# A change to a kernel

A Trainium2 kernel in raw Bass. Each change is traced through the code before it is run; then its result is given, and at the end why.

## The inputs

From the reference program:

~~~python
D_MODEL = 1024
BATCH = 1
SEQ = 512
DEPTH = 2
MLSTM_HEADS = 4
MLSTM_QK_DIM = 64
MLSTM_V_DIM = 128
MLSTM_QK_W = MLSTM_HEADS * MLSTM_QK_DIM
MLSTM_W = MLSTM_HEADS * MLSTM_V_DIM
MLSTM_CHUNK = 128
QK_CONV = 4
FORGET_BIAS = 3.0
ATTN_HEADS = 8
ATTN_KV_HEADS = 2
ATTN_HEAD_DIM = 64
ATTN_W = ATTN_HEADS * ATTN_HEAD_DIM
ATTN_KV_W = ATTN_KV_HEADS * ATTN_HEAD_DIM
WINDOW = 128
ROPE_THETA = 10000.0
MIX_W = MLSTM_W + ATTN_W
SPLITS = (MLSTM_QK_W, MLSTM_QK_W, MLSTM_W, MLSTM_W, 2 * MLSTM_HEADS, ATTN_W, ATTN_KV_W, ATTN_KV_W)
IN_W = sum(SPLITS)
D_FF = 2816
FFN_CONV = 3
EPS = 1e-6
GRID_W = 64
CTX_LEN = 256
D_MIX = D_MODEL
HEAD_DIM = 64
POOL_GROUPS = 4
POOL_WINDOWS = (2, 4, 8, 16)
POOL_DIM = D_MIX // 4
POOL_GROUP_DIM = POOL_DIM // POOL_GROUPS
NA_HEADS = (D_MIX - POOL_DIM) // 2 // HEAD_DIM
NA_DIM = NA_HEADS * HEAD_DIM
NA_KH = 8
NA_KW = 16
RET_HEADS = (D_MIX - POOL_DIM - NA_DIM) // HEAD_DIM
RET_DIM = RET_HEADS * HEAD_DIM
RET_CHUNK = 128
CONV_W = 3
def setup_inputs(seed=0):
    out = dict(first_inputs(seed))
    for name, value in second_inputs(seed + 1).items():
        if name != "x":
            out[name + "_2"] = value
    return out
def setup_inputs(seed=0):
    import zlib
    import numpy as np
    out = dict(_drawn_inputs(seed))
    spreads = {}
    factors = {'attn_sinks': 2.714,
     'b_mod_2': 3.808,
     'norm1_g_2': 8.0,
     'pool_scale_2': 8.0,
     'na_rpb_2': 31.717,
     'ret_decay_fwd_2': 3.651,
     'ret_decay_bwd_2': 3.618,
     'ret_gn_g_2': 8.0,
     'norm2_g_2': 8.0,
     'conv_b_2': 8.0,
     'final_g_2': 8.083}
    for name, (base, spread) in spreads.items():
        noise = np.random.default_rng([zlib.crc32(name.encode()), seed]).standard_normal(out[name].shape)
        drawn = base * np.exp(spread * noise) if base else spread * noise
        out[name] = __import__('jax').numpy.asarray(drawn.astype(out[name].dtype))
    for name, factor in factors.items():
        out[name] = (out[name] * factor).astype(out[name].dtype)
    return out
~~~

## The kernel

This version passes the check below. Parts that the changes do not touch are left out, as marked.

~~~python
from contextlib import ExitStack
import numpy as np
import concourse.bass as bass
from concourse import mybir
F32 = mybir.dt.float32
F32R = mybir.dt.float32r
ALU = mybir.AluOpType
ACT = mybir.ActivationFunctionType
AX = mybir.AxisListType
P = 128
D = 1024
DC = D // P
SEQ = 512
# ... lines 14 to 19 left out
PAIR = 2 * P
MOD_TILES = 6 * D // P
GT1, Q1, K1, O1, V1, AQ1, AK1, AV1 = 0, 1, 3, 5, 9, 13, 17, 18
# ... lines 23 to 28 left out
GRID = 64
# ... lines 30 to 43 left out
C1_MASK, C1_COS, C1_SIN, C1_RP, C1_SELI, C1_SELF, C1_SELB = 0, 256, 768, 1280, 1408, 1536, 1664
# ... lines 45 to 63 left out
        self.sem = ctx.enter_context(nc.semaphore(name))
        self.base = 0
        self.n = 0
    def at(self, n):
        return n + self.base
# ... lines 69 to 71 left out
def later(n):
    return not isinstance(n, int) or n > 0
def at(i, n=1):
    return slice(i, i + n) if isinstance(i, int) else bass.ds(i, n)
def build(nc, a, out):
    ctx = ExitStack()
    with ctx:
# ... lines 79 to 90 left out
        X = sb("X", [P, DC, TOK])
# ... lines 92 to 112 left out
        U = [sb(f"U{s}", [P, SEQ], offset=o_tmp + (2 + 2 * s) * TOK * 4) for s in range(2)]
# ... lines 114 to 117 left out
        CST1 = sb("CST1", [P, C1_N])
        COND = sb("COND", [P, DC, 2 * P], offset=o_cst1)
        CS = sb("CS", [P, C_SMALL])
        IDENT, BLK, RROT = CS[:, 0:128], CS[:, 128:256], CS[:, 256:384]
        MODBUF = [sb(f"MODBUF{i}", [P, DC, P], offset=o_stage - (i + 1) * D * 4) for i in range(2)]
        MODBUF += [sb(f"MODBUF{2 + i}", [P, DC, P], offset=o_tmp + i * D * 4) for i in range(2)]
        ONES = sb("ONES", [P, P])
# ... lines 125 to 127 left out
        MEAN = sb("MEAN", [P, P])
# ... lines 129 to 135 left out
        Z1 = sb("Z1", [P, N1, SEQ], offset=o_big)
        GH = sb("GH", [P, HALF, TOK], F32R, offset=o_big)
        GL = sb("GL", [P, HALF, TOK], F32R, offset=o_big + HALF * TOK * 4)
# ... lines 139 to 141 left out
        PS = [ctx.enter_context(nc.psum_tensor(f"PS{i}", [P, 1024], F32)) for i in range(4)]
        sig = {}
        def S(name):
            if name not in sig:
                sig[name] = Signal(nc, ctx, name)
            return sig[name]
# ... lines 148 to 190 left out
        def idle(pe, n, bank):
            for _ in range(n):
                pe.matmul(PS[bank][:, 0:P], MEAN[:], MEAN[:], start=True, stop=True)
# ... lines 194 to 258 left out
        class HeadSquares:
            PAIRS = ((0, 1), (2, 3), (4, 5), (6, 7), (0, 2), (4, 6), (0, 4))
# ... lines 261 to 315 left out
        class MixHead(Head):
# ... lines 317 to 357 left out
            def begin(self, pe, seg):
                first = seg.tiles[0:3]
# ... lines 360 to 369 left out
        class RetentionHead(Head):
# ... lines 371 to 429 left out
            def begin(self, pe, seg):
                rs = ranges(self.tokens)
                first = seg.tiles[0:3]
# ... lines 433 to 519 left out
        class NormHead(Head):
# ... lines 521 to 532 left out
            def act(self, act):
                n = self.tokens
                self.before.wait_mean(act)
                if self.gain:
                    self.first.act(act)
                    act.wait_ge(ctx_in.sem, ctx_in.at(16))
                    for c in range(DC):
# ... lines 540 to 542 left out
                        act.activation(SQ[c % 2][:, 0:n], X[:, c, 0:n], ACT.Square).then_inc(xsq_done.sem, 1)
# ... lines 544 to 551 left out
            def dve(self, dve):
                if self.gain:
                    self.first.wait(dve)
# ... lines 555 to 562 left out
                def normed(c):
                    if c > 1:
                        dve.wait_ge(h_lo.sem, h_lo.at(self.h0 + c - 1))
                    for st, (t0, tn) in enumerate(rs):
                        ins = dve.scalar_tensor_tensor(
                            out=T1[c % 2][:, t0:t0 + tn], in0=X[:, c, t0:t0 + tn], scalar=self.scale(c, st),
                            in1=RSTD[:, t0:t0 + tn], op0=ALU.mult, op1=ALU.mult)
                    ins.then_inc(t_done.sem, 1)
# ... lines 571 to 580 left out
            def pe(self, pe):
                if self.gain:
                    self.first.wait_log(pe)
# ... lines 584 to 606 left out
        class Run:
            def __init__(self, parts, ring, opening=False):
# ... lines 609 to 614 left out
                for head, segments in parts:
                    head.run = self
                    head.plan(self)
                    for seg in segments:
                        seg.head, seg.tiles = head, []
                        accs = columns(seg.tokens)
                        if tiles and tiles[-1].seg.tokens != seg.tokens:
                            turns, changed = 0, len(tiles)
                        if seg.squares:
                            seg.sums = self.squares = Squares(self, seg.n)
                        for t in range(seg.n):
# ... lines 626 to 631 left out
                            for k0, k1 in zip(edges, edges[1:]):
                                u = len(self.units)
                                unit = Unit(u, u % ring, u // ring, tile, k0, k1)
# ... lines 635 to 664 left out
            def load(self, sp, u):
                unit = self.units[u]
# ... lines 667 to 669 left out
                sp.dma_start(STAGE[unit.slot][:, 0:(unit.k1 - unit.k0) * P],
                             seg.weights[seg.first + unit.tile.t][:, unit.k0 * P:unit.k1 * P]
                             ).then_inc(w_loaded[unit.slot].sem, 16)
            def split_high(self, act, u):
                unit = self.units[u]
                size = (unit.k1 - unit.k0) * P
                act.wait_ge(w_loaded[unit.slot].sem, w_loaded[unit.slot].at(16 * (unit.nth + 1)))
                act.activation(WH[unit.slot][:, 0:size], STAGE[unit.slot][:, 0:size], ACT.Copy).then_inc(w_hi.sem, 1)
            def split_low(self, dve, u):
                unit = self.units[u]
                size = (unit.k1 - unit.k0) * P
                dve.wait_ge(w_hi.sem, w_hi.at(u + 1))
                dve.tensor_tensor(WL[unit.slot][:, 0:size], STAGE[unit.slot][:, 0:size],
                                  WH[unit.slot][:, 0:size].bitcast(F32), ALU.subtract).then_inc(w_lo.sem, 1)
            def wait_acc(self, eng, tile):
                eng.wait_ge(unit_done.sem, unit_done.at(tile.units[-1].u + 1))
            def sync(self, sp):
                first = self.loaded
# ... lines 688 to 741 left out
            def act_out(self, act, tile):
                seg, t = tile.seg, tile.t
                n = seg.tokens
                if seg.kind == "hidden":
# ... lines 746 to 759 left out
                    if s == 1:
# ... lines 761 to 766 left out
                        act.activation(seg.gh[:, t // 2, 0:n], CV[:, 0:n], ACT.Copy).then_inc(g_hi.sem, 1)
# ... lines 768 to 776 left out
            def dve_out(self, dve, tile, split):
                seg, t = tile.seg, tile.t
                n = seg.tokens
                if seg.kind == "hidden":
                    s, p = t % 2, tile.hid // 2
                    buf = (CG, CV)[s]
                    if seg.late:
# ... lines 784 to 788 left out
                        src, last = U[s], filtered
                    else:
                        src, last = None, acc_free
                    dve.wait_ge(own_done.sem, own_done.at(tile.hid + 1))
                    for m, (k, shift) in enumerate(seg.others):
# ... lines 794 to 803 left out
                        ins.then_inc((tap_done if m == 0 else last).sem, 1)
                    if s == 1:
                        dve.wait_ge(silu_done.sem, silu_done.at(p + 1))
                        dve.wait_ge(last.sem, last.at((tile.flt if seg.late else tile.n) + 1))
# ... lines 808 to 814 left out
            def pe_chunk(self, pe, tile, k):
# ... lines 816 to 818 left out
                unit = tile.units[0] if k < tile.units[0].k1 else tile.units[1]
                if k == unit.k0:
                    pe.wait_ge(w_lo.sem, w_lo.at(unit.u + 1))
# ... lines 822 to 828 left out
            def tensor(self, pe):
# ... lines 830 to 832 left out
                for head, segments in self.parts:
                    head.pe(pe)
                    for i, seg in enumerate(segments):
                        first = seg.tiles[0:seg.together]
# ... lines 837 to 864 left out
            def scalar(self, act):
                for head, segments in self.parts:
                    head.act(act)
                    for i, seg in enumerate(segments):
                        tiles = seg.tiles
                        if i == 0 and head.late:
                            for u in tiles[0].splits:
                                self.split_high(act, u)
                            head.squares.wait_mean(act)
# ... lines 874 to 877 left out
                        for t, tile in enumerate(tiles):
# ... lines 879 to 885 left out
                            if any(product.n + 1 == 2 * MOD_N for product in tile.products):
                                act.activation(COND[:], X[:, :, SEQ:TOK], ACT.Copy).then_inc(cond_kept.sem, 1)
# ... lines 888 to 974 left out
        MXB = h1("MXB", [P, 4, SEQ])
        h1("ROWS_HI", [P, 8, SEQ])
        NUM = Z1[:, Q1:Q1 + 4, :]
        VT = h1("VT", [P, 4, SEQ])
        WT = [h1(f"WT{i}", [P, SEQ]) for i in range(2)]
# ... lines 980 to 986 stand in the diff
        PX = [b1(f"PX{i}", [P, 2, PAIR + 1]) for i in range(2)]
        PTT = [b1(f"PTT{i}", [P, 2, PAIR]) for i in range(2)]
        QK = b1("QK", [P, 4, SEQ])
        GT = SM[:, 0:16]
        qk_own, conv_done, qk_done = S("qk_own"), S("conv_done"), S("qk_done")
        head_ln, head_rstd, head_ps, hg_done, head_out = (
            S(n) for n in ("head_ln", "head_rstd", "head_ps", "hg_done", "head_out"))
        ROWS1 = [AQ1, AQ1 + 1, AQ1 + 2, AQ1 + 3, V1, V1 + 1, V1 + 2, V1 + 3]
        gate_ps, gate_in, exp1_done, ln_done = S("gate_ps"), S("gate_in"), S("exp1_done"), S("ln_done")
        abs_done, cum_done, g_done, m_done = S("abs_done"), S("cum_done"), S("g_done"), S("m_done")
        class MixPrep:
# ... lines 998 to 1013 left out
            def act(self, act, run, tile):
# ... lines 1015 to 1021 left out
                if 5 <= t < 9:
                    c = t - 5
                    act.wait_ge(conv_done.sem, conv_done.at(3 * c + 3))
                    act.activation(QK[:, c, :], QK[:, c, :], ACT.Silu).then_inc(qk_done.sem, 1)
                if t == 8:
                    act.wait_ge(gate_in.sem, gate_in.at(1))
                    act.activation(AB, XF, ACT.Abs).then_inc(abs_done.sem, 1)
                    act.wait_ge(abs_done.sem, abs_done.at(1))
                    act.activation(AB, AB, ACT.Exp, scale=-1.0).then_inc(exp1_done.sem, 1)
                    act.wait_ge(exp1_done.sem, exp1_done.at(1))
                    act.activation(AB, AB, ACT.Ln, bias=ONES[:, 0:1]).then_inc(ln_done.sem, 1)
# ... lines 1033 to 1037 left out
            def dve(self, dve, run, tile):
                VEC, t = self.vec, tile.t
                if 3 <= t < 7:
                    c = t - 3
                    dve.wait_ge(qk_own.sem, qk_own.at(c + 1))
                    for tap_ in range(3):
# ... lines 1044 to 1046 left out
                        dve.scalar_tensor_tensor(
                            out=QK[:, c, d:SEQ], in0=Z1[:, Q1 + c, 0:SEQ - d],
                            scalar=VEC[:, V1_CW + c * 4 + tap_:V1_CW + c * 4 + tap_ + 1],
                            in1=QK[:, c, d:SEQ], op0=ALU.mult, op1=ALU.add).then_inc(conv_done.sem, 1)
                if t == 7:
                    dve.wait_ge(gate_ps.sem, gate_ps.at(1))
                    dve.tensor_scalar(XF, PS[2][:, 0:SEQ], VEC[:, V1_GF:V1_GF + 1], None, ALU.add).then_inc(gate_in.sem, 1)
                    dve.wait_ge(gate_ps.sem, gate_ps.at(2))
                    dve.tensor_scalar(LI, PS[2][:, SEQ:], VEC[:, V1_GI:V1_GI + 1], None, ALU.add).then_inc(gate_in.sem, 1)
                if t == 8:
                    dve.wait_ge(gate_in.sem, gate_in.at(2))
                if t == 9:
# ... lines 1059 to 1065 left out
                    dve.tensor_tensor(GG, LI, CUM, ALU.subtract).then_inc(g_done.sem, 1)
                    dve.wait_ge(g_done.sem, g_done.at(1))
                    dve.tensor_tensor_scan(MX, GG, GG, 0.0, ALU.max, ALU.max).then_inc(m_done.sem, 1)
                    dve.wait_ge(m_done.sem, m_done.at(1))
                    dve.scalar_tensor_tensor(out=CUM, in0=CUM, scalar=-1.0, in1=MX, op0=ALU.mult, op1=ALU.subtract)
        def mix1(VEC, ahead):
            names = ("gt_ps", "gt_done", "mx_ps", "mx_free", "em_done", "t_ps", "t_free", "rot_ps", "sin_done", "cos_done",
                     "rope_done")
            gt_ps, gt_done, mx_ps, mx_free, em_done, t_ps, t_free, rot_ps, sin_done, cos_done, rope_done = (
                S(n) for n in names)
            s_ps, masked, sink_set, max_step, exp_done, norm_step, pt_ps, pt_done, pv_done, o_done = (
                S(n) for n in ("s_ps", "masked", "sink_set", "max_step", "exp_done", "norm_step", "pt_ps", "pt_done",
                               "pv_done", "o_done"))
# ... lines 1079 to 1102 stand in the diff
                return slice(32 * h, 32 * h + 32)
            with block() as b:
                @b.sync
                def _(sp):
                    ahead.loaded = 4
# ... lines 1108 to 1110 left out
                def _(pe):
                    def rotate(n):
                        if later(n - 1):
                            pe.wait_ge(rope_done.sem, rope_done.at(n - 1))
                        pe.matmul(SC_PS[:, n % 2, :], CST1[:, C1_RP:C1_RP + P], Z1[:, rope[n], :],
                                  start=True, stop=True).then_inc(rot_ps.sem, 1)
# ... lines 1117 to 1131 stand in the diff
                        for n in turned_at.get(s, ()):
                            turned_rows(n)
                        for n in rotated_at.get(s, ()):
                            rotate(n)
                    def scores(u):
                        j, n = divmod(u, NB)
                        if later(u):
# ... lines 1139 to 1141 left out
                        lo, k0 = (0, (n - 1) * P) if n else (P, 0)
                        for e in range(2):
                            ins = pe.matmul(SC_PS[:, e, lo:PAIR], Z1[half(e), AQ1 + j, n * P:n * P + P],
                                            Z1[half(e), AK1, k0:(n + 1) * P], start=True, stop=True)
                        ins.then_inc(s_ps.sem, 1)
# ... lines 1147 to 1153 stand in the diff
                            for e in range(2):
                                ins = pe.transpose(PT_PS[:, m, e, :], PX[u % 2][:, e, m * P:m * P + P], IDENT)
                        ins.then_inc(pt_ps.sem, 1)
                    def mixed(u):
# ... lines 1158 to 1230 stand in the diff
                                       bias=GT[:, 4 * i + h:4 * i + h + 1]).then_inc(w_exp.sem, 1)
                    def turned_rows(n):
# ... lines 1233 to 1239 stand in the diff
                        if later(u - 1):
                            act.wait_ge(pt_ps.sem, pt_ps.at(u - 1))
                        for e in range(2):
                            act.activation(PX[u % 2][:, e, lo:], PW[u % 2][:, e, lo:], ACT.Exp, bias=NMX[u % 2][:, e:e + 1],
                                           accum_out=SUMS[u % 2][:, e:e + 1]).then_inc(exp_done.sem, 1)
                    def turned(u):
                        m0 = 0 if u % NB else 1
                        act.wait_ge(pt_ps.sem, pt_ps.at(u + 1))
                        if later(u - 1):
                            act.wait_ge(pv_done.sem, pv_done.at(u - 1))
                        act.activation(PTT[u % 2][:, m0:, :], PS[1][:, m0 * PAIR:SEQ].rearrange("p (m q) -> p m q", q=PAIR),
# ... lines 1251 to 1263 stand in the diff
                    for n in turned_at[-1]:
                        turned_rows(n)
# ... lines 1266 to 1273 stand in the diff
                        for n in turned_at.get(s, ()):
                            turned_rows(n)
                        if s == 3:
# ... lines 1277 to 1284 stand in the diff
                            c = s - U + 3
                            act.wait_ge(o_done.sem, o_done.at(NB * (c + 1)))
                            ahead.first_head.copied(act, c)
                @b.gpsimd
                def _(pool):
                    def cosine(n):
                        pool.wait_ge(rot_ps.sem, rot_ps.at(n + 1))
                        pool.tensor_tensor(Z1[:, rope[n], :], Z1[:, rope[n], :], CST1[:, C1_COS:C1_COS + SEQ],
                                           ALU.mult).then_inc(cos_done.sem, 1)
                    def sinks(u):
                        j, n = divmod(u, NB)
                        if later(u - 1):
                            pool.wait_ge(exp_done.sem, exp_done.at(2 * u - 2))
                        sink = VEC[:, V1_SINK:V1_SINK + 8].rearrange("p (e j) -> p e j", e=2)
                        pool.tensor_copy(PW[u % 2][:, :, PAIR:PAIR + 1], sink[:, :, j:j + 1]).then_inc(sink_set.sem, 1)
# ... lines 1300 to 1312 left out
                def _(dve):
                    def rotated(n):
# ... lines 1315 to 1320 left out
                        dve.tensor_tensor(Z1[:, c, :], Z1[:, c, :], SC_PS[:, n % 2, :], ALU.add).then_inc(rope_done.sem, 1)
# ... lines 1322 to 1335 left out
                    def normed(u):
                        lo = 0 if u % NB else P
                        dve.wait_ge(exp_done.sem, exp_done.at(2 * u + 2))
                        dve.reciprocal(SUMS[u % 2], SUMS[u % 2]).then_inc(norm_step.sem, 1)
                        dve.wait_ge(norm_step.sem, norm_step.at(3 * u + 1))
                        for e in range(2):
                            dve.tensor_scalar(PX[u % 2][:, e, lo:PAIR], PX[u % 2][:, e, lo:PAIR], SUMS[u % 2][:, e:e + 1],
                                              None, ALU.mult).then_inc(norm_step.sem, 1)
                    def store_rows(u):
                        j, n = divmod(u, NB)
# ... lines 1346 to 1362 stand in the diff
                        dve.wait_ge(den2_done.sem, den2_done.at(2 * p + 2))
                        dve.tensor_tensor(DEN2[half(p), :], DEN2[half(p), :], EM2[half(p), :], ALU.max).then_inc(d_done.sem, 1)
                    def add_den(p):
                        dve.wait_ge(hms.sem, hms.at(2 * p + 2))
                        dve.wait_ge(d_done.sem, d_done.at(p + 1))
                        dve.tensor_tensor(MEAN2[half(p), :], DEN_PS[half(p), :], DEN2[half(p), :],
# ... lines 1369 to 1395 stand in the diff
                            ahead.first_head.low(dve, s - U + 2)
# ... lines 1397 to 1403 stand in the diff
        CR_REST = CR_N - CR_DP
        CR = sb("CR", [P, CR_REST], offset=o_h + 2 * DC * TOK * 4 - 4 * CR_REST)
        CRT = sb("CRT", [P, CR_DP], offset=o_cst1 + 2 * SEQ * 4)
        assert CR_DP <= C1_N - 2 * SEQ
        st = region(o_stage, 3 * 2 * D * 4)
# ... lines 1409 to 1411 left out
        BM = [sb(f"BM{i}", [P, 2 * PAIR], offset=o_slot[3] + i * 2 * PAIR * 4) for i in range(4)]
        bias_in, table_in = [S(f"bias_in{i}") for i in range(4)], S("table_in")
        def bias_load(sp, layer, n):
            c, k = divmod(n, 4)
# ... lines 1416 to 1500 left out
        def attention_and_retention(tokens, VEC, layer, ahead):
            kinds = 4 if tokens == SEQ else 6
            PAIRS = 3
            units = [(c, k) for c in range(PAIRS) for k in range(kinds)]
            U = len(units)
            NB = SEQ // P
            per = NB + (2 if tokens == TOK else 0)
            N = PAIRS * per
            R = PAIRS
# ... lines 1510 to 1517 left out
            s_ps, masked, max_step, exp_done, norm_step, pt_ps, pt_done, pv_done, o_done = (
# ... lines 1519 to 1525 left out
            ret_ps, p_done, ret_pv, y_done = (S(n) for n in ("ret_ps", "p_done", "ret_pv", "y_done"))
# ... lines 1527 to 1537 left out
            def half(e):
                return slice(64 * e, 64 * e + 64)
            def first_key(u):
                return 0 if local(units[u][1]) else PAIR
            with block() as b:
# ... lines 1543 to 1592 left out
                def _(pe):
# ... lines 1594 to 1610 left out
                    def turn(u):
                        if later(u):
                            pe.wait_ge(o_done.sem, o_done.at(u))
# ... lines 1614 to 1618 left out
                    def mixed(u):
                        c, k = units[u]
                        blocks = range(4) if local(k) else (2, 3)
                        pe.wait_ge(pt_done.sem, pt_done.at(u + 1))
# ... lines 1623 to 1644 left out
                    def ret_scores(n):
                        c, i = divmod(n, per)
                        if later(n):
                            pe.wait_ge(p_done.sem, p_done.at(n))
# ... lines 1649 to 1666 left out
                    def ret_mixed(n):
                        c, i = divmod(n, per)
                        pe.wait_ge(p_done.sem, p_done.at(n + 1))
# ... lines 1670 to 1686 left out
                    def pooled():
                        pe.wait_ge(exp_done.sem, exp_done.at(2 * U))
                        pe.wait_ge(pt_done.sem, pt_done.at(U))
# ... lines 1690 to 1719 left out
                def _(act):
# ... lines 1721 to 1728 left out
                    def turned(u):
# ... lines 1730 to 1733 left out
                        act.activation(PTN[u % 2][:, :, lo:], PT_PS[:, :, lo:], ACT.Copy).then_inc(pt_done.sem, 1)
# ... lines 1735 to 1739 left out
                    def strips(c, e):
                        lf, lb = (VEC[:, v + 2 * c + e:v + 2 * c + e + 1] for v in (V2_LF, V2_LB))
                        strip = STRIP[c % 2][:, e, :]
                        if c > 1:
                            act.wait_ge(p_done.sem, p_done.at(per * (c - 1)))
# ... lines 1745 to 1763 left out
                    def keep_rows(c):
# ... lines 1765 to 1767 left out
                        act.activation(Z[:, RQ + c, 0:SEQ], YROWS, ACT.Copy).then_inc(y_done.sem, 1)
# ... lines 1769 to 1802 left out
                def _(dve):
# ... lines 1804 to 1815 left out
                    def normed(u):
                        lo = first_key(u)
                        dve.wait_ge(exp_done.sem, exp_done.at(2 * u + 2))
                        dve.reciprocal(SUMS[u % 2], SUMS[u % 2]).then_inc(norm_step.sem, 1)
                        dve.wait_ge(norm_step.sem, norm_step.at(3 * u + 1))
                        for e in range(2):
                            dve.tensor_scalar(PN[u % 2][:, e, lo:], PN[u % 2][:, e, lo:], SUMS[u % 2][:, e:e + 1], None,
                                              ALU.mult).then_inc(norm_step.sem, 1)
                    def store_rows(u):
                        c, k = units[u]
                        dve.wait_ge(pv_done.sem, pv_done.at(u + 1))
                        if u == 0:
                            dve.wait_ge(vt_ps.sem, vt_ps.at(len(starts)))
                        if local(k):
                            dve.tensor_copy(grid(Z[:, NV + c, 0:SEQ], (0, 8), 16 * k, 16),
                                            PROWS.rearrange("p (r c) -> p r c", c=16)).then_inc(o_done.sem, 1)
                        else:
                            dve.tensor_copy(Z[:, NV + c, SEQ + (k - 4) * P:SEQ + (k - 3) * P],
                                            PROWS).then_inc(o_done.sem, 1)
# ... lines 1835 to 1846 left out
                    def weigh(n):
# ... lines 1848 to 1853 left out
                        dve.scalar_tensor_tensor(out=PR[n % 2][:, :, 0:tn], in0=RS_PS[:, :, 0:tn], scalar=0.125,
                                                 in1=STRIP[c % 2][:, :, (3 - kb) * P:(3 - kb) * P + tn],
                                                 op0=ALU.mult, op1=ALU.mult).then_inc(p_done.sem, 1)
                    def keep_states(c):
# ... lines 1858 to 1861 left out
                        for e in range(2):
                            dve.tensor_copy(ST[half(e), :, half(e)],
                                            STATES[half(e), :].rearrange("p (d m) -> p d m", d=2)).then_inc(st_kept.sem, 1)
# ... lines 1865 to 1882 left out
            done(s_ps=U, masked=4 * PAIRS, max_step=2 * U, exp_done=2 * U, norm_step=3 * U, pt_ps=U, pt_done=U, pv_done=U,
                 o_done=U, **{f"bias_in{i}": 16 * PAIRS for i in range(4)}, zeroed=1, rot_ps=2 * R, sin_done=2 * R,
# ... lines 1885 to 1887 left out
        def store(z, tokens, first=0):
# ... lines 1889 to 1897 left out
        def store_by_block(other, tokens, first, width, scale=1.0):
# ... lines 1899 to 1927 left out
        def ffn1(l):
            segments = []
            for half in range(2):
                segments += [
                    Segment(a["w_up"], (2 * l + half) * 2 * HALF, 2 * HALF, DC, HH1, HL1, SEQ, kind="hidden",
                            half=half, gh=GH1, gl=GL1, own=2, others=((1, 1), (0, 2)), vec=VEC1[l],
# ... lines 1934 to 1959 left out
        def out2(l):
            tokens = TOK if l == 0 else SEQ
            return [Segment(a["w_out2"], l * DC, DC, DC, *rows2(tokens), tokens, out_dve=gated_by(l, 2, tokens),
                            squares=lambda t: X[:, t, 0:tokens], together=3)]
        def ffn2(l):
            tokens = TOK if l == 0 else SEQ
            segments = []
            for half in range(2):
                segments += [
                    Segment(a["w_up2"], (2 * l + half) * 2 * HALF, 2 * HALF, DC, *rows2(tokens), tokens, kind="hidden",
                            half=half, gh=GH if l == 0 else GH1, gl=GL if l == 0 else GL1, own=1,
                            others=((0, 1), (2, -1)), vec=VEC2[l], tap_col=V2_CW, bias_col=V2_CB,
                            together=1 if half else 3),
                    Segment(a["w_down2"], (2 * l + half) * DC, DC, HALF, GH if l == 0 else GH1, GL if l == 0 else GL1,
                            tokens, ready=half * HALF, out_dve=gated_by(l, 5, tokens),
                            squares=(lambda t: X[:, t, 0:tokens]) if half else None)]
# ... lines 1976 to 1999 left out
def constants():
# ... lines 2001 to 2037 left out
    for k in range(4):
        col = 16 * k + i % 16
        first = np.clip(col - 8, 0, GRID - 16)
# ... lines 2041 to 2068 left out
    out.update(consts=small, const1=c1, const_ret=cr)
# ... lines 2070 to 2100 left out
    out.update(w_in=np.concatenate(w_in), w_out=np.concatenate(w_out), w_up=np.concatenate(w_up),
               w_down=np.concatenate(w_down), vec1=np.stack(vec))
# ... lines 2103 to 2144 left out
    out.update(w_in2=np.concatenate(w_in), w_out2=np.concatenate(w_out), w_up2=np.concatenate(w_up),
               w_down2=np.concatenate(w_down), w_mod=np.concatenate(w_mod), vec2=np.stack(vec),
               pool_w=np.stack(pw), na_bias=np.stack(bias), final=cols(v["final_g_2"]))
# ... lines 2148 to 2168 left out
~~~

## The check

Each version is built for the chip and then run in the instruction-level simulator with its race detector on. The run must end, and the outputs must be finite and agree with the reference within bounds. A version can fail by a data race, a semaphore race, a deadlock, NaN or inf, wrong values, a read of memory that it has not written, or a refusal by the build. The simulator fills memory that was never written with NaN and refuses most reads of bytes that still belong to an earlier tile.

## Change 1, to the kernel above

~~~diff
--- before.py
+++ after.py
@@ -980,7 +980,7 @@
         PT = [h1(f"PT{i}", [P, SEQ]) for i in range(2)]
         t1 = region(o_tmp, 5 * TOK * 4)
         XF, AB, LI, CUM, HG0, HG1, DEN2 = (t1(n, [P, SEQ])[:] for n in ("XF", "AB", "LI", "CUM", "HG0", "HG1", "DEN2"))
-        MX, GG, EM2, HG, MEAN2, HSQ = AB, LI, CUM, [HG0, HG1], XF, AB
+        MX, GG, EM2, HG, MEAN2, HSQ = AB, LI, CUM, [HG0, HG1], XF, [AB, HG1]
         AVT = GG.rearrange("p (n d) -> p n d", d=P)
         b1 = region(o_big + N1 * SEQ * 4, (N2 * TOK - N1 * SEQ - 2 * D) * 4)
         PW = [b1(f"PW{i}", [P, 2, PAIR + 1]) for i in range(2)]
@@ -1079,24 +1079,29 @@
             c_ps, w_exp, w_done, p_done, num_done, num_kept = (
                 S(n) for n in ("c_ps", "w_exp", "w_done", "p_done", "num_done", "num_kept"))
             hsq_done, den2_done, hms, d_done, v_done = (S(n) for n in ("hsq_done", "den2_done", "hms", "d_done", "v_done"))
+            den_done = S("den_done")
             rope = [AK1, AQ1, AQ1 + 1, AQ1 + 2, AQ1 + 3]
             NB = SEQ // P
             U = 4 * NB
             LAG = 3
             steps = range(U + LAG + 1)
-            turns = [("values", 0), ("values", 1), ("values", 2), ("values", 3), ("keys", 0), ("peak", 1), ("peak", 2),
+            turns = [("values", 0), ("peak", 1), ("values", 1), ("values", 2), ("values", 3), ("keys", 0), ("peak", 2),
                      ("peak", 3)]
-            turned_at = {-1: (0, 1), 0: (2, 3), 1: (4, 5), 2: (6, 7)}
+            turned_at = {-1: (0, 1), 0: (2, 3, 4, 5), 1: (6,), 2: (7,)}
+            turned_half = [0, 1, 0, 1, 0, 1, 0, 0]
+            value_turn = [0, 2, 3, 4]
             rotated_at = {-1: (0, 1), 0: (2, 3), 1: (4,)}
             SC_PS = PS[0][:].rearrange("p (e s) -> p e s", e=2)
             PT_PS = PS[1][:, 0:SEQ].rearrange("p (m e q) -> p m e q", m=2, e=2)
-            O_PS = PS[1][:, SEQ:SEQ + P]
+            O_PS = PS[1][:, 0:P]
             T_PS = [PS[1][:, 0:SEQ], PS[1][:, SEQ:]]
             C_PS = [PS[2][:, 0:SEQ], PS[2][:, SEQ:]]
-            NUM_PS, DEN_PS = PS[3][:, 0:SEQ], PS[3][:, SEQ:]
+            NUM_PS, DEN_PS = [PS[3][:, 0:SEQ], PS[3][:, SEQ:]], PS[1][:, SEQ:]
             NMX = [SM[:, 32 + 16 * i:34 + 16 * i] for i in range(2)]
             SUMS = [SM[:, 40 + 16 * i:42 + 16 * i] for i in range(2)]
             READY = 3
+            def unit(m):
+                return m // (2 * NB) * 2 + m % 2, m % (2 * NB) // 2
             def half(e):
                 return slice(64 * e, 64 * e + 64)
             def rows32(h):
@@ -1117,15 +1122,16 @@
                     def turned_rows(n):
                         kind, x = turns[n]
                         if later(n - 1):
-                            pe.wait_ge(t_free.sem, t_free.at(n - 1))
+                            pe.wait_ge(t_free.sem, t_free.at(n if turned_half[n] == turned_half[n - 1] else n - 1))
+                        to = T_PS[turned_half[n]]
                         if kind == "values":
                             for c in range(4):
-                                ins = pe.transpose(T_PS[n % 2][:, c * P:c * P + P], Z1[:, V1 + c, x * P:x * P + P], IDENT)
+                                ins = pe.transpose(to[:, c * P:c * P + P], Z1[:, V1 + c, x * P:x * P + P], IDENT)
                         elif kind == "keys":
                             for i in range(NB):
-                                ins = pe.transpose(T_PS[n % 2][:, i * P:i * P + P], Z1[:, AV1, i * P:i * P + P], IDENT)
+                                ins = pe.transpose(to[:, i * P:i * P + P], Z1[:, AV1, i * P:i * P + P], IDENT)
                         else:
-                            ins = pe.matmul(T_PS[n % 2], CST1[:, C1_SELB + x * P:C1_SELB + x * P + P], MX,
+                            ins = pe.matmul(to, CST1[:, C1_SELB + x * P:C1_SELB + x * P + P], MX,
                                             start=True, stop=True)
                         ins.then_inc(t_ps.sem, 1)
                     def prepare(s):
@@ -1147,7 +1153,7 @@
                     def turn(u):
                         pe.wait_ge(norm_step.sem, norm_step.at(3 * u + 3))
                         if later(u):
-                            pe.wait_ge(pt_done.sem, pt_done.at(u))
+                            pe.wait_ge(o_done.sem, o_done.at(u))
                         else:
                             pe.wait_ge(t_free.sem, t_free.at(len(turns)))
                         for m in ((0, 1) if u % NB else (1,)):
@@ -1158,73 +1164,78 @@
                         n = u % NB
                         blocks = (0, 1) if n else (1,)
                         pe.wait_ge(pt_done.sem, pt_done.at(u + 1))
-                        if later(u):
-                            pe.wait_ge(o_done.sem, o_done.at(u))
                         for m in blocks:
                             for e in range(2):
                                 ins = pe.matmul(O_PS[half(e), :], AVT[:, n - 1 + m, half(e)],
                                                 PTT[u % 2][:, m, e * P:e * P + P], start=(m == blocks[0]), stop=(m == 1))
                         ins.then_inc(pv_done.sem, 1)
-                    def key_scores(m):
-                        h, i = divmod(m, NB)
-                        r = half(h % 2)
-                        if later(m - 1):
-                            pe.wait_ge(p_done.sem, p_done.at(m - 1))
-                        pe.matmul(C_PS[m % 2][:, 0:SEQ - i * P], QK[r, 2 + h // 2, i * P:i * P + P],
-                                  QK[r, h // 2, i * P:SEQ], start=True, stop=True).then_inc(c_ps.sem, 1)
+                    def key_scores(first):
+                        if first:
+                            pe.wait_ge(p_done.sem, p_done.at(first))
+                        for m in (first, first + 1):
+                            h, i = unit(m)
+                            r = half(h % 2)
+                            pe.matmul(C_PS[m % 2][:, 0:SEQ - i * P], QK[r, 2 + h // 2, i * P:i * P + P],
+                                      QK[r, h // 2, i * P:SEQ], start=True, stop=True).then_inc(c_ps.sem, 1)
                     def summed(m):
-                        h, i = divmod(m, NB)
+                        h, i = unit(m)
                         pe.wait_ge(p_done.sem, p_done.at(m + 1))
-                        if m < NB:
-                            pe.wait_ge(t_free.sem, t_free.at(m + 1))
+                        if h < 2:
+                            pe.wait_ge(t_free.sem, t_free.at(value_turn[i] + 1))
                         if m == 0:
                             pe.wait_ge(mx_free.sem, mx_free.at(1))
                             pe.wait_ge(gt_done.sem, gt_done.at(1))
-                        if i == 0 and later(h):
-                            pe.wait_ge(num_kept.sem, num_kept.at(h))
-                        w = PT[m % 2][:, 0:SEQ - i * P]
-                        pe.matmul(NUM_PS[:, i * P:], VT[:, i, h * P:h * P + P], w, start=(i == 0), stop=(i == NB - 1))
-                        pe.matmul(DEN_PS[rows32(h), i * P:], ONES[:, 0:32], w,
+                        if i == 0 and h > 1:
+                            pe.wait_ge(num_kept.sem, num_kept.at(h - 1))
+                        pe.matmul(NUM_PS[h % 2][:, i * P:], VT[:, i, h * P:h * P + P], PT[m % 2][:, 0:SEQ - i * P],
                                   start=(i == 0), stop=(i == NB - 1)).then_inc(num_done.sem, 1)
+                    def weights_summed(last):
+                        if last == 1:
+                            pe.wait_ge(t_free.sem, t_free.at(6))
+                        for m in (last - 1, last):
+                            h, i = unit(m)
+                            ins = pe.matmul(DEN_PS[rows32(h), i * P:], ONES[:, 0:32], PT[m % 2][:, 0:SEQ - i * P],
+                                            start=(i == 0), stop=(i == NB - 1))
+                        ins.then_inc(den_done.sem, 1)
                     def mean_square(h):
                         pe.wait_ge(hsq_done.sem, hsq_done.at(h + 1))
                         pe.wait_ge(den2_done.sem, den2_done.at(h + 1))
-                        pe.matmul(DEN_PS[rows32(h), :], MEAN[:, 0:32], HSQ, start=True, stop=True).then_inc(hms.sem, 1)
-                    pe.matmul(NUM_PS, CST1[:, C1_SELB:C1_SELB + P], MX, start=True, stop=True).then_inc(mx_ps.sem, 1)
+                        pe.matmul(DEN_PS[rows32(h), :], MEAN[:, 0:32], HSQ[h % 2], start=True, stop=True).then_inc(hms.sem, 1)
+                    pe.matmul(NUM_PS[0], CST1[:, C1_SELB:C1_SELB + P], MX, start=True, stop=True).then_inc(mx_ps.sem, 1)
                     for i in range(NB):
-                        ins = pe.transpose(DEN_PS[:, i * P:i * P + P], GG[:, i * P:i * P + P], IDENT)
+                        ins = pe.transpose(NUM_PS[1][:, i * P:i * P + P], GG[:, i * P:i * P + P], IDENT)
                     ins.then_inc(gt_ps.sem, 1)
                     key_scores(0)
                     prepare(-1)
                     for s in steps:
                         a = s - LAG
-                        if s == U - 1:
-                            idle(pe, 6, 2)
-                        if s < U:
-                            summed(s)
-                        else:
+                        if s >= U:
                             idle(pe, 2, 2)
                         if 1 <= a <= U:
                             mixed(a - 1)
+                        if s < U:
+                            summed(s)
+                            if s % 2:
+                                weights_summed(s)
                         if 0 <= a < U:
                             if s >= U:
                                 idle(pe, 2, 2)
                             turn(a)
                         if 0 <= a < U - 2:
                             scores(a + 2)
-                        if s + 1 < U:
+                        if s % 2 and s + 1 < U:
                             key_scores(s + 1)
                         prepare(s)
                         if a == -1:
                             scores(0)
                             scores(1)
-                        if s >= 5 and s % NB == 1 and s // NB <= 4:
-                            mean_square(s // NB - 1)
+                        if s in (9, 10, U + 1, U + 2):
+                            mean_square((9, 10, U + 1, U + 2).index(s))
                     idle(pe, 3, 2)
                 @b.scalar
                 def _(act):
                     def weights(m):
-                        h, i = divmod(m, NB)
+                        h, i = unit(m)
                         if later(m - 1):
                             act.wait_ge(p_done.sem, p_done.at(m - 1))
                         act.activation(WT[m % 2][:, 0:SEQ - i * P], MXB[:, h, i * P:], ACT.Exp, scale=-1.0,
@@ -1233,7 +1244,7 @@
                         kind, x = turns[n]
                         act.wait_ge(t_ps.sem, t_ps.at(n + 1))
                         out = VT[:, x, :] if kind == "values" else MXB[:, x, :] if kind == "peak" else GG
-                        act.activation(out, T_PS[n % 2], ACT.Copy).then_inc(t_free.sem, 1)
+                        act.activation(out, T_PS[turned_half[n]], ACT.Copy).then_inc(t_free.sem, 1)
                     def exponent(u):
                         lo = 0 if u % NB else P
                         act.wait_ge(max_step.sem, max_step.at(u + 1))
@@ -1251,13 +1262,14 @@
                                        ACT.Copy).then_inc(pt_done.sem, 1)
                     def squares(h):
                         act.wait_ge(num_kept.sem, num_kept.at(h + 1))
+                        act.wait_ge(den_done.sem, den_done.at(NB * (h // 2 + 1)))
                         act.activation(DEN2[rows32(h), :], DEN_PS[rows32(h), :], ACT.Square,
                                        scale=float(np.sqrt(EPS * P / D))).then_inc(den2_done.sem, 1)
-                        if later(h):
-                            act.wait_ge(hms.sem, hms.at(h))
-                        act.activation(HSQ, NUM[:, h, :], ACT.Square).then_inc(hsq_done.sem, 1)
+                        if h > 1:
+                            act.wait_ge(hms.sem, hms.at(h - 1))
+                        act.activation(HSQ[h % 2], NUM[:, h, :], ACT.Square).then_inc(hsq_done.sem, 1)
                     act.wait_ge(mx_ps.sem, mx_ps.at(1))
-                    act.activation(MXB[:, 0, :], NUM_PS, ACT.Copy).then_inc(mx_free.sem, 1)
+                    act.activation(MXB[:, 0, :], NUM_PS[0], ACT.Copy).then_inc(mx_free.sem, 1)
                     act.wait_ge(mx_free.sem, mx_free.at(1))
                     act.wait_ge(gt_done.sem, gt_done.at(1))
                     weights(0)
@@ -1266,8 +1278,8 @@
                     for s in steps:
                         a = s - LAG
                         if s + 1 < U:
-                            if (s + 1) % NB == 0:
-                                act.wait_ge(t_free.sem, t_free.at(5 + (s + 1) // NB))
+                            if s + 1 in (1, 2 * NB, 2 * NB + 1):
+                                act.wait_ge(t_free.sem, t_free.at({1: 2, 2 * NB: 7, 2 * NB + 1: 8}[s + 1]))
                             weights(s + 1)
                         if 0 <= a + 1 < U:
                             exponent(a + 1)
@@ -1277,8 +1289,8 @@
                             act.activation(EM2, EM2, ACT.Exp, scale=2.0, bias=LNE[:, 0:1]).then_inc(em_done.sem, 1)
                         if 0 <= a < U:
                             turned(a)
-                        if s >= 4 and s % NB == 0 and s // NB <= 4:
-                            squares(s // NB - 1)
+                        if s in (8, 9, U, U + 1):
+                            squares((8, 9, U, U + 1).index(s))
                         if U - 4 <= s < U - 4 + READY:
                             ahead.split_high(act, s - U + 4)
                         if U - 3 <= s < U:
@@ -1346,17 +1358,17 @@
                         dve.wait_ge(pv_done.sem, pv_done.at(u + 1))
                         dve.tensor_copy(Z1[:, AQ1 + j, n * P:n * P + P], O_PS).then_inc(o_done.sem, 1)
                     def weigh(m):
-                        h, i = divmod(m, NB)
+                        h, i = unit(m)
                         dve.wait_ge(c_ps.sem, c_ps.at(m + 1))
                         dve.wait_ge(w_done.sem, w_done.at(m + 1))
                         if later(m - 1):
-                            dve.wait_ge(num_done.sem, num_done.at(m - 1))
+                            dve.wait_ge(den_done.sem, den_done.at(m // 2))
                         dve.scalar_tensor_tensor(
                             out=PT[m % 2][:, 0:SEQ - i * P], in0=C_PS[m % 2][:, 0:SEQ - i * P], scalar=0.125,
                             in1=WT[m % 2][:, 0:SEQ - i * P], op0=ALU.mult, op1=ALU.mult).then_inc(p_done.sem, 1)
                     def keep_num(h):
-                        dve.wait_ge(num_done.sem, num_done.at(NB * (h + 1)))
-                        dve.tensor_copy(NUM[:, h, :], NUM_PS).then_inc(num_kept.sem, 1)
+                        dve.wait_ge(num_done.sem, num_done.at(2 * NB * (h // 2 + 1) - 1 + h % 2))
+                        dve.tensor_copy(NUM[:, h, :], NUM_PS[h % 2]).then_inc(num_kept.sem, 1)
                     def larger(p):
                         if p == 0:
                             dve.wait_ge(em_done.sem, em_done.at(1))
@@ -1369,27 +1381,25 @@
                                           ALU.add).then_inc(v_done.sem, 1)
                     dve.wait_ge(gt_ps.sem, gt_ps.at(1))
                     dve.tensor_copy(GT.rearrange("p (i h) -> p i h", i=4),
-                                    DEN_PS.rearrange("p (i h r) -> p i h r", i=4, h=4)[:, :, :, 0]).then_inc(gt_done.sem, 1)
+                                    NUM_PS[1].rearrange("p (i h r) -> p i h r", i=4, h=4)[:, :, :, 0]).then_inc(gt_done.sem, 1)
                     for s in steps:
                         a = s - LAG
-                        if 0 < a < U:
-                            normed(a)
                         if s < U:
                             weigh(s)
-                        if a == 0:
+                        if 0 <= a < U:
                             normed(a)
+                        if 1 <= a <= U:
+                            store_rows(a - 1)
                         for n in rotated_at.get(s - 1, ()):
                             rotated(n)
                         if 0 <= a + 1 < U:
                             masked_max(a + 1)
-                        if s < U and s % NB == NB - 1:
-                            keep_num(s // NB)
-                        if 1 <= a <= U:
-                            store_rows(a - 1)
-                        if s in (9, U + 1):
-                            larger(s // (U + 1))
+                        if s < U and s % (2 * NB) >= 2 * NB - 2:
+                            keep_num(s // (2 * NB) * 2 + s % 2)
                         if s in (10, U + 2):
-                            add_den(s // (U + 2))
+                            larger(s // (U + 2))
+                        if s in (11, U + 3):
+                            add_den(s // (U + 3))
                         if U - 3 <= s < U - 3 + READY:
                             ahead.split_low(dve, s - U + 3)
                         if U - 2 <= s <= U:
@@ -1397,7 +1407,7 @@
             done(gt_ps=1, gt_done=1, mx_ps=1, mx_free=1, em_done=1, t_ps=8, t_free=8,
                  rot_ps=5, sin_done=5, cos_done=5, rope_done=5, s_ps=U, masked=U, sink_set=8, max_step=U, exp_done=2 * U,
                  norm_step=3 * U, pt_ps=U, pt_done=U, pv_done=U, o_done=U, c_ps=U, w_exp=U, w_done=U, p_done=U, num_done=U,
-                 num_kept=4, hsq_done=4, den2_done=4, hms=4, d_done=2, v_done=2)
+                 num_kept=4, den_done=U // 2, hsq_done=4, den2_done=4, hms=4, d_done=2, v_done=2)
         PADX, PADC, PADN = 8, SEQ + 16, TOK + 24
         PP = [sb(f"PP{i}", [P, PADN], offset=o) for i, o in enumerate((
             o_big + RG * TOK * 4, o_big + RG * TOK * 4 + PADN * 4, o_tmp + 2 * D * 4))]
~~~

### Trace

1. Hunks in order.
 - HSQ becomes `[AB, HG1]`.
 - New semaphore `den_done`. `turns` is reordered, with `turned_half` and `value_turn`. O_PS moves to PS[1] bank 0, columns 0:128. NUM_PS becomes the two banks of PS[3]. DEN_PS moves to PS[1] bank 1. `unit(m)` interleaves two heads.
 - PE: waits in `turned_rows`, `turn` and `mixed` change. `key_scores` works in pairs. `summed` is split from `weights_summed`. `mean_square` moves to steps 9, 10, 17, 18.
 - ACT: `weights`, the `turned_rows` source, `squares` at 8, 9, 16, 17, and new t_free waits.
 - DVE: `weigh` waits on den_done, `keep_num` gets new counts, `store_rows` is earlier, `larger` and `add_den` are one step later.
 - `done` gains `den_done=U // 2`.

2. Constants: NB=4, U=16, steps 0..19. `unit`: m=0→(0,0), 1→(1,0), 6→(0,3), 7→(1,3), 8→(2,0), 15→(3,3). Every (h,i) occurs once, with i ascending for each head.

3. Turn buffers: can a turn overwrite an unread half? Halves are 0,1,0,1,0,1,0,0. Turns 2 to 6 wait t_free 1 to 5, and each such count includes the ACT copy of turn n-2, the previous user of that half. Turn 7 shares half 0 with turn 6 and waits `t_free.at(n)`=7. Turns 0 and 1 use separate banks. ACT drains 0,1 before step 0, then 2..5, 6, 7, in the order PE issues them.

4. Do the consumers wait on the right turn? VT x comes from turns 0,2,3,4; `value_turn[i] + 1` gives 1,3,4,5. Heads 2 and 3 come after PE has passed 5. MXB 1 is turn 1, and `weights(1)` waits 2. MXB 2 is turn 6, and weights(8) waits 7. MXB 3 is turn 7, and weights(9) waits 8. Keys are turn 5, and `turn(0)` waits 8 before any `mixed`. The copy into GG waits t_ps 6, which is later on PE than the gate transposes reading GG; PE matmuls complete in order.

5. Start: mx goes to NUM_PS[0], gate transposes to NUM_PS[1]. summed(0) waits mx_free 1 and gt_done 1 before the first overwrite of bank 0, and summed(1) is later on the same queue, so bank 1 is covered as well. `key_scores(0)` writes both C_PS banks unwaited. The old gate reads of PS[2] were in an earlier stage, and MX and GG here derive from LI, which was read from the second half.

6. C_PS and PT. key_scores(2) waits p_done 2, so both banks have been read. While it writes bank 1, weigh(2) may read bank 0: different banks. weigh(2) and weigh(3) wait `den_done.at(m // 2)`=1; that increment sits on the denominator matmul of m=1, after every read of PT[0] and PT[1]. At m=15 the wait is 7, from `weights_summed(13)`. Total increments are 8, equal to `U // 2`. The pair is closed.

7. DEN_PS: its bank last held turn 5, and `weights_summed(1)` waits t_free 6. Interleaved starts for heads 0 and 1 could clear one another's bits? They write partitions 0-31 and 32-63; the Trainium skill's PSUM page puts the zero region at bank times written quadrants, so neither start touches the other group. Heads 2 and 3 use quadrants 2 and 3.

8. Concurrent access in that bank: ACT's squares(0), squares(1) and DVE's add_den(0) read quadrants 0 and 1 while PE accumulates quadrants 2 and 3. The same page reports different quadrants of one bank as clean. Within a quadrant: squares(h) waits den_done 4 or 8; mean_square(h) waits den2_done h+1; add_den waits hms 2 or 4.

9. NUM: keep_num(0) at step 6 waits 8-1+0=7, and the seventh summed is m=6, the last of head 0. keep_num(1) waits 8, then 15 and 16. summed(8) waits num_kept 1, summed(9) waits 2. DVE reads bank 0 while PE writes bank 1.

10. PT_PS and O_PS now share bytes. mixed(u) waits pt_done u+1, so ACT has read the transposes. turn(u+1) waits o_done u+1, so DVE has read O_PS. The dropped o_done wait in `mixed(u)` is implied: PE passed o_done u in `turn(u)`. The dropped pt_done wait of `turn(u)` was passed in mixed(u-1), now earlier in the same step. In `mixed`, halves use separate quadrants, and each start precedes its own m=1 add.

11. Cycles, early trips. Step 0 on PE: turns 2..5 need ACT's copies in order; rotate(2), rotate(3) need rope_done 1, 2 from DVE's step 0. Step 1: summed(1) needs weigh(1); den needs turn 5 copied by ACT in step 0; key_scores(2) follows; turn 6 needs t_free 5. Step 2: ACT's exponent(0) precedes its turn 7. It needs masked_max(0), which needs scores(0), which follows PE's turn 7 matmul, which needs only t_free 7 from ACT's step 1. No cycle.

12. Middle trip, step 4 (a=1). mixed(0) needs turned(0) of step 3. summed(4) needs weigh(4), whose c_ps 5 and den_done 2 come from PE step 3. DVE then runs normed(1) and store_rows(0), and turn(1) gets norm_step 6 and o_done 1. masked_max(2) releases scores(3). Odd step 7: mixed(3), summed(7), den, turn(4), scores(6), key_scores(8) each need only DVE step 7 work; keep_num(1) needs num_done 8, already issued.

13. Tail. squares(2) at 16 needs num_kept 3, den_done 8, hms 1. mean_square(2) is at 17, squares(3) at 17, mean_square(3) at 18. larger: 10//18=0 and 18//18=1, with den2_done 2 and 4. add_den: 11//19=0 and 19//19=1, with hms 2 and 4; step 19 exists. mixed(15) and store_rows(15) run at 19. The copy for c=2 at step 15 needs o_done 12, from store_rows(11) that same step, with its mixed(11) fed by ACT step 14. `idle` writes PS[2] only after PE passed p_done 16.

14. HSQ: AB's last use as MX is turn 7, and ACT waited t_ps 8 before step 8. HG1 is a region tile of its own, bytes 10240..12288 of o_tmp; squares(3) waits hms 2 before rewriting it. The visible calls during this block, `copied` and `low`, have hidden bodies, so another HG1 user there cannot be ruled out; no printed line shows one. The Pool body is partly hidden also; its w_done count stays U.

15. Operands keep their shapes: denominator outputs start at 32h with 32 columns, the NUM output is at most 512 fp32 in one bank, and DVE reads one PSUM tensor per instruction. One extra semaphore is added; the total in use is not printed.

16. Weighing: the riskiest access is O_PS over PT_PS, closed by `o_done.at(u)` in `turn` and `pt_done.at(u + 1)` in `mixed`. Next is the DEN_PS bank shared by quadrants, closed by t_free 6 and den_done. No fault appears in the printed lines. Residual risk lies in hidden bodies using HG1 or HSQ. The forecast is that the version passes.

Verdict before the run: it passes the check (chance of passing: 86 in 100).

### Result

The version passed the check. It also gave the right result on a Trainium2 chip.

## Why change 1 passed

A near version failed with a data race:

~~~text
PsumBankConflict: PSUM bank conflict (core 0): DVE READ(PS0) and the earlier PE WRITE(PS0) both use PSUM bank 0, partitions 0-31, and nothing orders them: the earlier instruction is PE instruction #541 and engine DVE is only synchronized with PE instructions through #539.
Prior Instruction I-1190 :  PE Matmult wait:S[pt_done]>=1 out=[dt.float32@PS0_set+256:[[1024, 64], [1, 128]]] in=[dt.float32@PTT0_133_set+256:[[512, 128], [1, 128]], dt.float32@LI_124_set:[[512, 128], [1, 64]]] start_tensor_calc=True stop_tensor_calc=True tile_size=(128, 64) tile_position=(0, 0) 
[cut]
~~~

From that version to this one (the hunks that bear on the fault; 4 others are left out):

~~~diff
--- before.py
+++ after.py
@@ -1094,5 +1094,5 @@
             SC_PS = PS[0][:].rearrange("p (e s) -> p e s", e=2)
             PT_PS = PS[1][:, 0:SEQ].rearrange("p (m e q) -> p m e q", m=2, e=2)
-            O_PS = PS[0][:, PAIR:PAIR + P]
+            O_PS = PS[1][:, 0:P]
             T_PS = [PS[1][:, 0:SEQ], PS[1][:, SEQ:]]
             C_PS = [PS[2][:, 0:SEQ], PS[2][:, SEQ:]]
@@ -1154,5 +1154,5 @@
                         pe.wait_ge(norm_step.sem, norm_step.at(3 * u + 3))
                         if later(u):
-                            pe.wait_ge(pt_done.sem, pt_done.at(u))
+                            pe.wait_ge(o_done.sem, o_done.at(u))
                         else:
                             pe.wait_ge(t_free.sem, t_free.at(len(turns)))
@@ -1165,6 +1165,4 @@
                         blocks = (0, 1) if n else (1,)
                         pe.wait_ge(pt_done.sem, pt_done.at(u + 1))
-                        if later(u):
-                            pe.wait_ge(o_done.sem, o_done.at(u))
                         for m in blocks:
                             for e in range(2):
~~~

The easiest break is the attention output, which needs a new place once `DEN_PS` takes `PS[1][:, SEQ:]`. Here `O_PS = PS[1][:, 0:P]` lies over `PT_PS`. PE issues `turn(u)` only after `o_done.at(u)`, so DVE has read the previous output. `mixed(u)` waits `pt_done.at(u + 1)`, so ACT has read the transposes. With the readers' own waits on `pt_ps` and `pv_done`, and `turn(0)`'s wait for `t_free` 8, these two waits separate every engine's use of that bank.

The near version had `O_PS = PS[0][:, PAIR:PAIR + P]`, columns that the scores leave unused in the `SC_PS` bank that holds e = 0. Its message names a PE matmul with `pt_done>=1`, `PTT0` and `PS0_set+256`: this is `mixed(0)`, m = 1, e = 0. The DVE instruction is not named; it is likely `masked_max(2)`, whose scores PE issued one step before `mixed(0)`. That fits only if it ran before `store_rows(0)`, as in the old kernel's order; the near version's DVE order is not printed. A wait for those scores cannot cover #541, and the printed waits of `mixed` covered only ACT's copy and the last output read. Disjoint columns do not help: the message and the Trainium skill's PSUM page both go by bank and 32-partition quadrant. By that page the overlap can raise `PSUM_COLLISION` on a chip (not run for the near version).

The trace in hindsight. The forecast was right. Step 10 decided it, with the `o_done` and `pt_done` handoff on the shared bank.

Step 12 is false in "each need only DVE step 7 work": `mixed(3)` waits `pt_done` 4, which ACT's `turned(3)` gives in its step 6. No cycle follows.

Step 10 holds. Its `mixed(a - 1)` already stood before `turn(a)` in the old kernel; the change only moves it ahead of `summed(s)` as well.

The other counts hold: `den_done` 7 at m = 15, `num_done` 7, 8, 15, 16, and `o_done` 12 for c = 2.

Steps 14 and 15 rested on left-out lines for HG1 users and the semaphore total; the pass settles both for the checker, and the chip gave the right result.

To carry over. When a PSUM result moves into the free columns of another buffer's bank, list every engine that touches that bank and quadrant and find a wait between each pair, since disjoint columns separate nothing.
